# A change to a kernel

A Trainium2 kernel in raw Bass. Each change is traced through the code before it is run; then its result is given, and at the end why.

## The inputs

From the reference program:

~~~python
D_MODEL = 1024
BATCH = 1
SEQ = 128
DEPTH = 1
DEC_BATCH = 1
DEC_SEQ = 1024
PAST_LEN = 128
GRID_W = 64
POS_BASE = 10000.0
EPS = 1e-6
N_MOD = 6
N_DIR = 2
D_MIX = D_MODEL
D_ML = D_MIX // 2
N_ML_HEADS = 4
ML_HEAD = D_ML // N_ML_HEADS
ML_CHUNK = 64
N_GATE = N_DIR * 2 * N_ML_HEADS
D_RG = D_MIX - D_ML
N_RG_BLOCKS = 8
RG_BLOCK = D_RG // N_RG_BLOCKS
RG_C = 8.0
CONV_W = 4
CONV_PAD_LEFT = 2
D_IN = 4 * D_ML + N_GATE + 2 * D_RG
N_EXPERTS = 64
TOP_K = 8
N_GROUPS = 8
TOPK_GROUPS = 4
D_EXPERT = 256
D_SHARED = 256
ROUTED_SCALE = 2.5
MOE_BLOCK = 128
kernel_name = 'hybrid_mlstm_rglru_moe_diffusion_step'
~~~

The reference program's inputs, by name, type and shape:

~~~text
x_prompt: float32 [1, 128, 1024]
x_sample: float32 [1, 1024, 1024]
c: float32 [1, 1024]
state_mlstm_C: float32 [1, 1, 2, 4, 128, 128]
state_mlstm_n: float32 [1, 1, 2, 4, 128]
state_mlstm_m: float32 [1, 1, 2, 4]
state_rglru_h: float32 [1, 1, 2, 512]
c_ctx: float32 [1024]
w_ada: float32 [1, 1024, 6144]
b_ada: float32 [1, 6144]
norm1: float32 [1, 1024]
w_in: float32 [1, 1024, 3088]
mlstm_gate_bias: float32 [1, 2, 2, 4]
mlstm_norm: float32 [1, 512]
rg_conv_w: float32 [1, 4, 512]
rg_conv_b: float32 [1, 512]
rg_wa: float32 [1, 2, 8, 64, 64]
rg_ba: float32 [1, 2, 512]
rg_wx: float32 [1, 2, 8, 64, 64]
rg_bx: float32 [1, 2, 512]
rg_lambda: float32 [1, 2, 512]
rg_norm: float32 [1, 512]
w_out: float32 [1, 1024, 1024]
norm2: float32 [1, 1024]
router_w: float32 [1, 1024, 64]
router_bias: float32 [1, 64]
exp_w1: float32 [1, 64, 1024, 256]
exp_w3: float32 [1, 64, 1024, 256]
exp_w2: float32 [1, 64, 256, 1024]
shared_w1: float32 [1, 1024, 256]
shared_w3: float32 [1, 1024, 256]
shared_w2: float32 [1, 256, 1024]
norm_final: float32 [1024]
~~~

## The kernel

This version passes the check below. Parts that the changes do not touch are left out, as marked.

~~~python
from contextlib import ExitStack
import concourse.bass as bass
from concourse import mybir
F32 = mybir.dt.float32
BF16 = mybir.dt.bfloat16
F32R = mybir.dt.float32r
I32 = mybir.dt.int32
ALU = mybir.AluOpType
ACT = mybir.ActivationFunctionType
AX = mybir.AxisListType.X
P = 128
D = 1024
KT = D // P
NCTX, NLAT = 128, 1024
N = NCTX + NLAT
NT = N // P
SPANS = [(0, NCTX), (NCTX, 512), (NCTX + 512, 512)]
SEGS = [(0, NCTX), (NCTX, NLAT)]
# ... lines 19 to 25 left out
BIG = 1e30
NE, NGRP, DE = 64, 8, 256
# ... lines 28 to 43 stand in the diff
    c = np.zeros((P, C_END), np.float32)
    c[:, C_ID:C_ID + P] = np.eye(P)
    c[:, C_TRI:C_TRI + P] = p[:, None] < p[None, :]
    c[:, C_IOTA:C_IOTA + P] = p[None, :]
    c[:, C_NEGF:C_NEGF + P] = np.where(p[:, None] <= p[None, :], 0.0, -BIG)
    c[:, C_NEGB:C_NEGB + P] = np.where(p[:, None] >= p[None, :], 0.0, -BIG)
# ... lines 50 to 60 stand in the diff
    quarter = D // 4
    omega = (1.0 / (10000.0 ** (np.arange(quarter, dtype=np.float32) / np.float32(quarter)))).astype(np.float32)
    ra = np.arange(NLAT // 64, dtype=np.float32)[:, None] * omega
# ... lines 64 to 70 stand in the diff
    def __call__(self, ins):
        self.n += 1
        ins.then_inc(self.sem, 1)
        self.eng.wait_ge(self.sem, self.n)
def feat(ap):
    return ap.rearrange("(i p) -> p i", p=P)
def small_loads(a, m):
    loads = [
        (m.cst[:, :], a["consts"]),
        (m.n1row[:, :], a["norm1"].to_broadcast([P, D])),
        (m.gbias[:, :], a["mlstm_gate_bias"][0].rearrange("d g h -> h (d g)")),
        (m.mlnc[:, :], feat(a["mlstm_norm"][0])),
        (m.rgnc[:, :], feat(a["rg_norm"][0])),
        (m.convb[:, :], feat(a["rg_conv_b"][0])),
# ... lines 85 to 97 left out
class Ring:
    def __init__(self, eng, banks, done, free):
        self.eng, self.banks, self.done, self.free, self.n = eng, banks, done, free, 0
    def fill(self):
        if self.n >= len(self.banks):
            self.eng.wait_ge(self.free, self.n - len(self.banks) + 1)
        return self.banks[self.n % len(self.banks)]
    def filled(self, ins):
        ins.then_inc(self.done, 1)
        self.n += 1
    def drain(self):
        self.eng.wait_ge(self.done, self.n + 1)
        return self.banks[self.n % len(self.banks)]
    def drained(self, ins):
        ins.then_inc(self.free, 1)
        self.n += 1
# ... lines 114 to 123 left out
def stage_norm1(nc, a, m):
    with ExitStack() as ctx:
        sb = lambda name, shape, dt=F32: ctx.enter_context(nc.sbuf_tensor(name, shape, dt))
        sem = lambda name: ctx.enter_context(nc.semaphore(name))
# ... lines 128 to 155 left out
        full, free = sem("full1"), sem("free1")
        mod_row = sem("mod_row")
        dch = sem("dve_chain1")
# ... lines 159 to 248 left out
        def _(act):
# ... lines 250 to 269 left out
            for kind, t in seq:
# ... lines 271 to 287 left out
                else:
# ... lines 289 to 293 left out
                    for g in range(4):
                        ins = act.activation(m.g4[:, g, t * P:(t + 1) * P], bank[0:H, g * P:(g + 1) * P],
# ... lines 296 to 339 left out
def stage_rglru(nc, a, o, m):
    with ExitStack() as ctx:
        sb = lambda name, shape, dt=F32: ctx.enter_context(nc.sbuf_tensor(name, shape, dt))
        sem = lambda name: ctx.enter_context(nc.semaphore(name))
# ... lines 344 to 347 left out
        xc, tr, ti, aa, sq, hb = (sb(f"rg_{n}", [P, N]) for n in ("xc", "tr", "ti", "aa", "sq", "hb"))
        rows = sb("rows", [P, 2, N])
# ... lines 350 to 360 left out
        full, free = sem("full2"), sem("free2")
        dch, ach, pch = sem("dve_chain2"), sem("act_chain2"), sem("pool_chain2")
# ... lines 363 to 373 left out
        starts = [0, NCTX + 3]
        block = ctx.enter_context(nc.Block())
# ... lines 376 to 381 stand in the diff
                sp.dma_start(wg[g % NWG][:, :, :], w_in[:, :, groups[g]:groups[g] + 256]).then_inc(s_win[g % NWG], 16)
                if g == 0:
# ... lines 384 to 390 left out
            sp.dma_start(o[4][0, 0].rearrange("d h -> h d"), mfin[:, :], allow_slow_non_contiguous=True).then_inc(s_out, 16)
            sp.wait_ge(dir_done, 2 * RT)
# ... lines 393 to 398 stand in the diff
            pool.memset(xrp[:, :], 0.0).then_inc(zeroed, 1)
            pool.memset(rows[:, :, :], 0.0).then_inc(zeroed, 1)
# ... lines 401 to 457 left out
        def _(act):
# ... lines 459 to 463 left out
            def xr(i):
# ... lines 465 to 468 left out
                for t0, nt in SPANS:
                    bank = ring.drain()
                    s = 0 if t0 < NCTX else 1
                    at = starts[s] + 2 + (t0 - SEGS[s][0])
# ... lines 473 to 482 left out
            for i in range(RT):
                for d in range(2):
                    for k in range(2):
                        if k == 0 and (i or d):
                            act.wait_ge(dir_done, 2 * i + d)
                        for t0, nt in SPANS:
                            bank = ring.drain()
                            dst = (tr, ti)[k]
# ... lines 491 to 543 left out
        def _(dve):
# ... lines 545 to 562 left out
            def conv_tile(i):
                dve.wait_ge(free, NJ_TILE * i + 3 - (6 if i else 0) + (extra(i)))
                for s, (t0, nt) in enumerate(SEGS):
                    for j in range(4):
                        src = xrp[:, starts[s] + j:starts[s] + j + nt]
                        wj = m.convw[:, j, i:i + 1]
                        if j == 0:
                            ins = dve.tensor_scalar(xc[:, t0:t0 + nt], src, wj, m.convb[:, i:i + 1], ALU.mult, ALU.add)
# ... lines 571 to 665 left out
def stage_mlstm(nc, a, o, m):
    with ExitStack() as ctx:
        sb = lambda name, shape, dt=F32: ctx.enter_context(nc.sbuf_tensor(name, shape, dt))
        sem = lambda name: ctx.enter_context(nc.semaphore(name))
# ... lines 670 to 674 left out
        S = sb("S", [P, 2, 2, H, P + 1])
# ... lines 676 to 682 left out
        PS, PM, PX = m.banks[2], m.banks[3], m.banks[4:8]
        full, free = sem("full3"), sem("free3")
        dch = sem("dve_chain3")
# ... lines 686 to 699 left out
        U = len(units)
# ... lines 701 to 799 left out
        def _(act):
            ring = Ring(act, m.ring, full, free)
            for mt in range(2 * H):
                dst, scale = ((qT, 1.0), (kT, float(P) ** -0.5))[mt // H]
# ... lines 804 to 809 left out
            for n in range(-1, U + 1):
                fins = sum(u[2] for u in units[:max(n, 0)])
                if n + 1 < U:
# ... lines 813 to 819 left out
                    for h in range(H):
                        ins = act.activation(kw[:, h, :], bank[:, h * P:(h + 1) * P], ACT.Copy, scale=m.cols[:, j, 1, h:h + 1])
# ... lines 822 to 829 left out
                if n >= 1 and units[n - 1][2]:
                    c = units[n - 1][1]
                    bank = ring.drain()
                    for h in range(H):
                        ins = act.activation(m.yT[:, h, c * P:(c + 1) * P], bank[:, h * P:(h + 1) * P], ACT.Copy,
                                             scale=m.mlnc[:, h:h + 1])
                    ring.drained(ins)
                if 0 <= n < U and units[n][2]:
# ... lines 838 to 841 left out
                    for h in range(H):
                        ins = act.activation(sqs[:, :], hbuf[:, c, h, :], ACT.Square, accum_out=ss[:, h:h + 1])
# ... lines 844 to 846 left out
        def _(dve):
            link = Chain(dve, dch)
            fins = 0
            first = 3 * 2 * H + NT
            for n in range(-1, U + 1):
                if n + 1 < U:
# ... lines 853 to 857 left out
                    for h in range(H):
                        ins = dve.scalar_tensor_tensor(eb[(n + 1) % 2][:, h, :], PM[:, h * P:(h + 1) * P],
                                                       m.cols[:, j, 0, h:h + 1], m.neg[d], ALU.add, ALU.add)
                    ins.then_inc(logw, 1)
                if 0 <= n < U:
# ... lines 863 to 865 left out
                    for h in range(H):
                        ins = dve.tensor_scalar(nd[:, h, :], px(4 + h), m.cols[:, j, 2, h:h + 1], None, ALU.mult)
                    link(ins)
                    for h in range(H):
                        ins = dve.tensor_tensor(nd[:, h, :], nd[:, h, :], px(h), ALU.add)
                    link(ins)
                    for h in range(H):
                        st = S[:, seq, d, h, :]
                        ins = dve.scalar_tensor_tensor(st, st, m.decb[:, h, d, c:c + 1], px(8 + h), ALU.mult, ALU.add)
# ... lines 875 to 892 left out
                if 0 <= n < U and units[n][2]:
# ... lines 894 to 899 left out
                    hb = hbuf[:, c, :, :]
                    jobs = first + (min(n + 2, U)) + sum(u[2] for u in units[:n + 1]) + sum(u[2] for u in units[:max(n - 1, 0)])
                    dve.wait_ge(free, jobs)
                    link(dve.scalar_tensor_tensor(hb, ob[:, :, :], 1.0, hb, ALU.add, ALU.mult))
                    dve.tensor_tensor(hb, hb, rs[:, :].unsqueeze(2).to_broadcast([P, H, P]), ALU.mult).then_inc(y_ready, 1)
                    dve.wait_ge(y_ready, fins)
def stage_route(nc, a, m):
    with ExitStack() as ctx:
        sb = lambda name, shape, dt=F32: ctx.enter_context(nc.sbuf_tensor(name, shape, dt))
        sem = lambda name: ctx.enter_context(nc.semaphore(name))
# ... lines 910 to 919 left out
        sc, sbias, work, chosen = (sb(f"rt_{n}", [P, NE]) for n in ("sc", "sb", "work", "chosen"))
        ex = [sb(f"rt_ex{j}", [P, NE]) for j in range(2)]
        top = sb("rt_top", [P, NGRP, 8])
# ... lines 923 to 933 stand in the diff
        s_wo, s_in, s_x = sem("ld_wo"), sem("ld_route"), [sem(f"ld_x2_{j}") for j in range(2)]
# ... lines 935 to 940 left out
        def _(sp):
# ... lines 942 to 946 left out
            def store(t):
                rows = slice(t * P, (t + 1) * P)
                sp.wait_ge(x2_new, t + 1)
                sp.dma_start(m.x2[rows, :], x[t % 2][:, :]).then_inc(s_x2[t % 2], 16)
                sp.wait_ge(hn_new, t + 1)
                sp.dma_start(m.hn2[rows, :], hn[t % 2][:, :]).then_inc(s_hn[t % 2], 16)
# ... lines 953 to 955 left out
            for s in range(2):
                for dst, part in ((gate, 2), (shift, 3), (scale, 4)):
                    sp.dma_start(dst[s][:, :], m.mods[s:s + 1, part * D:(part + 1) * D].to_broadcast([P, D])).then_inc(s_in, 16)
                    n_in += 1
            sp.dma_start(n2row[:, :], a["norm2"].to_broadcast([P, D])).then_inc(s_in, 16)
            sp.dma_start(rw[:, :, :], a["router_w"][0].rearrange("(k p) n -> p k n", p=P)).then_inc(s_in, 16)
            sp.dma_start(rbias[:, :], a["router_bias"].to_broadcast([P, NE])).then_inc(s_in, 16)
# ... lines 963 to 972 left out
        def _(pool):
            pool.memset(zero[:, :], 0.0).then_inc(zero_set, 1)
            pool.wait_ge(zero_set, 1)
            pool.wait_ge(mixed, 2)
            for t in range(ROWS // P):
# ... lines 978 to 983 stand in the diff
            def mix(t):
# ... lines 985 to 1000 left out
            for t in range(NT):
# ... lines 1002 to 1011 left out
                pe.wait_ge(free, ring.n)
# ... lines 1013 to 1019 left out
            pe.wait_ge(picked, NT + 1)
# ... lines 1021 to 1027 stand in the diff
        def _(act):
# ... lines 1029 to 1035 stand in the diff
                    act.wait_ge(x2_sq, t)
                act.activation(sq[:, :], x[t % 2][:, :], ACT.Square, accum_out=ss[:, t:t + 1]).then_inc(x2_sq, 1)
                for half in range(2):
                    bank = ring.drain()
                    ring.drained(act.activation(hT[t % 2][:, 4 * half:4 * half + 4, :],
# ... lines 1041 to 1044 left out
                ring.drained(act.activation(ex[t % 2][:, :], bank[:, 0:NE], ACT.Exp, scale=-1.0))
                if t >= 1:
                    place_out(t - 1)
            place_out(NT - 1)
# ... lines 1049 to 1055 stand in the diff
            link(dve.tensor_copy(trib[:, :], m.tri))
            link(dve.tensor_copy(onesb[:, :], m.ones))
# ... lines 1058 to 1063 left out
            def residual(t):
# ... lines 1065 to 1067 left out
                if t >= 2:
                    dve.wait_ge(s_hn[t % 2], 16 * (t // 2))
                    dve.wait_ge(full, jobs(t - 2) + 2)
                h = hn[t % 2]
                for half in range(2):
                    c = slice(half * 512, (half + 1) * 512)
                    ins = dve.tensor_tensor(h[:, c], m.banks[2 + 2 * (t % 2) + half][:, :], gate[s][:, c], ALU.mult)
# ... lines 1075 to 1083 left out
            def jobs(t):
                return 3 * t + max(t - 1, 0)
            def pick(t):
                dve.wait_ge(free, jobs(t) + 3)
# ... lines 1088 to 1090 left out
                for g in range(NGRP):
                    ins = dve.max(top[:, g, :], sbias[:, g * 8:(g + 1) * 8])
# ... lines 1093 to 1104 left out
                mk = mask[:, t, :]
                link(dve.tensor_scalar(mk, chosen[:, :], BIG, None, ALU.is_equal))
# ... lines 1107 to 1127 stand in the diff
            link(dve.tensor_copy(nb[:, :], m.ones[:, 0:NE]))
            for j in range(1, NT):
                link(dve.scalar_tensor_tensor(nb[:, :], cnt[:, :], float(P * j), nb[:, :], ALU.is_gt, ALU.add))
            link(dve.tensor_tensor_scan(incl[:, :], m.ones[:, 0:NE], nb[:, :], 0.0, ALU.mult, ALU.add))
# ... lines 1132 to 1156 stand in the diff
        sem = lambda name: ctx.enter_context(nc.semaphore(name))
        w13 = sb("w13", [P, WSLOT, 2, KT, DE])
        w2 = sb("w2", [P, WSLOT, 2, D])
# ... lines 1160 to 1209 stand in the diff
                slot = e % WSLOT
                if r is not None:
# ... lines 1212 to 1219 left out
            def down_weights(e, r=None):
# ... lines 1221 to 1223 left out
                    p2 = wd[e]
                else:
# ... lines 1226 to 1237 stand in the diff
            def next_down(e, n, r=None):
                sp.wait_ge(down_done, ends(e - WSLOT, r))
                down_weights(e, r)
                sp.wait_ge(s_w2[e % WSLOT], 16 * n)
# ... lines 1242 to 1246 left out
            for e in range(WSLOT):
                sp.wait_ge(s_w[e], 32)
                sp.sem_inc(w_ready, 1)
# ... lines 1250 to 1265 left out
        @block.gpsimd
        def _(pool):
# ... lines 1268 to 1302 stand in the diff
            hold(gathered[0], n * 16 + 32)
# ... lines 1304 to 1316 stand in the diff
                    pe.wait_ge(xt_low, b)
                for k in range(KT):
                    mm = pe.transpose(b_turn[k // 4][:, (k % 4) * P:(k % 4 + 1) * P], xg[j][:, k:D:KT], m.ident)
# ... lines 1320 to 1327 stand in the diff
                    pe.wait_ge(h_done, b)
                (xh, xl), (wh, wl) = xT[j], wup[j]
# ... lines 1330 to 1333 left out
                mm.then_inc(up_done, 1)
            def turn_h(b, j):
                pe.wait_ge(h_done, b + 2)
                for i in range(2):
                    mm = pe.transpose(b_h[:, i * P:(i + 1) * P], hb[j][:, i:DE:2], m.ident)
                mm.then_inc(ht_out, 1)
            def down(b, j):
# ... lines 1341 to 1343 left out
                pe.wait_ge(ht_ready, b + 1)
                pe.wait_ge(y_act, b + 1)
                for half in range(2):
                    for i in range(2):
                        mm = pe.matmul(b_down[half][:, :], hT[:, i, :],
                                       w2[:, bass.ds(slot, 1), i, half * 512:(half + 1) * 512].rearrange("p s n -> p (s n)"),
                                       start=(i == 0), stop=(i == 1))
# ... lines 1351 to 1367 stand in the diff
        @block.scalar
        def _(act):
            def xt(b, j):
                act.wait_ge(turned, b + 1)
                if not (isinstance(b, int) and b < 2):
                    act.wait_ge(up_done, b - 1)
                act.activation(xT[j][0][:, 0:4, :], b_turn[0][:, :].rearrange("p (k n) -> p k n", k=4), ACT.Copy)
                act.activation(xT[j][0][:, 4:8, :], b_turn[1][:, :].rearrange("p (k n) -> p k n", k=4), ACT.Copy).then_inc(xt_ready, 1)
            def silu(b, j):
                act.wait_ge(up_done, b + 1)
                if not (isinstance(b, int) and b < 2):
                    act.wait_ge(h_done, b)
                act.activation(hs[j][:, :], b_up[j][:, 0:DE], ACT.Silu).then_inc(act_done, 1)
            def ht(b):
                act.wait_ge(ht_out, b + 2)
# ... lines 1383 to 1389 stand in the diff
                e = expert(act, b)
                act.wait_ge(w_ready, e + 1)
                if not (isinstance(b, int) and b < 2):
                    act.wait_ge(up_done, b - 1)
                for half in HALVES:
                    act.activation(part13(wup[j][0], half), raw13(e % WSLOT, half), ACT.Copy).then_inc(w_high, 1)
            n = pairs(act)
            act.sem_inc(y_act, 1)
# ... lines 1398 to 1402 left out
            with act.Fori(0, n) as r:
                for u in range(2):
                    ht(r * 2 + u)
                    high(r * 2 + (u + 2), u)
                    silu(r * 2 + (u + 1), 1 - u)
                    xt(r * 2 + (u + 2), u)
# ... lines 1409 to 1448 stand in the diff
                    dve.wait_ge(up_done, b - 1)
                for i in range(2):
# ... lines 1451 to 1495 stand in the diff
        sem = lambda name: ctx.enter_context(nc.semaphore(name))
        gate = [sb(f"gate6_{s}", [P, D]) for s in range(2)]
# ... lines 1498 to 1502 left out
        dch, x_new, x_sq, y_new = (sem(n) for n in ("dve_chain6", "x3_new", "x3_sq", "y_new"))
        block = ctx.enter_context(nc.Block())
        @block.sync
        def _(sp):
            for s in range(2):
                sp.dma_start(gate[s][:, :], m.mods[s:s + 1, 5 * D:6 * D].to_broadcast([P, D])).then_inc(s_in, 16)
            sp.dma_start(nfrow[:, :], a["norm_final"].unsqueeze(0).to_broadcast([P, D])).then_inc(s_in, 16)
            for t in range(NT):
# ... lines 1511 to 1513 left out
                sp.dma_start(y[t % 3][:, :], m.yacc[t * P:(t + 1) * P, :]).then_inc(s_x[t % 3], 16)
        @block.gpsimd
        def _(pool):
            for t in range(NT):
                pool.wait_ge(y_new, t + 1)
                dst = o[0][0] if t == 0 else o[1][0, (t - 1) * P:t * P, :]
                pool.dma_start(dst, x[t % 3][:, :]).then_inc(s_out[t % 3], 16)
# ... lines 1521 to 1552 left out
def program(nc, a, o):
    m = Bag()
    with ExitStack() as ctx:
        sb = lambda name, shape, dt=F32: ctx.enter_context(nc.sbuf_tensor(name, shape, dt))
        sem = lambda name: ctx.enter_context(nc.semaphore(name))
        dram = lambda name, shape: nc.dram_tensor(name, shape, F32, kind="Internal").ap()
        m.mods, m.x1, m.x2 = dram("mods_scratch", (2, 6 * D)), dram("x1_scratch", (N, D)), dram("x2_scratch", (N, D))
        m.hn2, m.yacc = dram("hn2_scratch", (ROWS, D)), dram("yacc_scratch", (ROWS, D))
        m.banks = [ctx.enter_context(nc.psum_tensor(f"bank{j}", [P, 512], F32)) for j in range(8)]
        m.ring = m.banks[0:2]
        m.cst = sb("cst", [P, C_END])
        m.ident, m.tri, m.iota = m.cst[:, C_ID:C_ID + P], m.cst[:, C_TRI:C_TRI + P], m.cst[:, C_IOTA:C_IOTA + P]
        m.neg = [m.cst[:, C_NEGF:C_NEGF + P], m.cst[:, C_NEGB:C_NEGB + P]]
        m.sel = m.cst[0:H, C_SEL:C_SEL + H * P].rearrange("p (h t) -> p h t", h=H)
        m.ones = m.cst[:, C_ONE:C_ONE + P]
        m.epsc = m.cst[:, C_EPS:C_EPS + 1]
        m.ld = sem("ld_small")
# ... lines 1570 to 1579 stand in the diff
            m.convw, m.h0c = sbm("convw", [P, 4, RT]), sbm("h0c", [P, 2, RT])
            m.lam, m.bgate = sbm("lam", [P, 2 * RT]), sbm("bgate", [P, 2, 2, RT])
# ... lines 1582 to 1593 left out
def kernel(**inputs):
    import numpy as np
# ... lines 1596 to 1604 stand in the diff
        a[name] = nc.dram_tensor(f"in_{name}", x.shape, mybir.dt.from_np(x.dtype), kind="ExternalInput").ap()
    o = [nc.dram_tensor(f"out_{i}", s, F32, kind="ExternalOutput").ap() for i, s in enumerate(OUTPUTS)]
# ... lines 1607 to 1609 left out
~~~

## The check

Each version is built for the chip and then run in the instruction-level simulator with its race detector on. The run must end, and the outputs must be finite and agree with the reference within bounds. A version can fail by a data race, a semaphore race, a deadlock, NaN or inf, wrong values, a read of memory that it has not written, or a refusal by the build. The simulator fills memory that was never written with NaN and refuses most reads of bytes that still belong to an earlier tile. The race detector takes semaphore waits and drains, with what follows from them, as order. Queue order serves between TensorE's matmuls and transposes, except in the row-tile case below; on another engine it does not order a compute instruction's write after an earlier compute instruction's read, whatever the distance. It also counts as data races, when nothing orders them, two engines on one PSUM bank and 32-partition quadrant, reads included; two matmuls from different row tiles of one tiling mode into one bank and quadrant; and two Pool instructions in which different Q7 cores both read or both write the same 16 partitions, the cores being counted from each operand's start partition. A wait on an engine's compute instruction covers its earlier compute instructions. Most reads of SBUF or PSUM bytes last written under another tensor's name are refused, padding included.

## Change 1, to the kernel above

~~~diff
--- before.py
+++ after.py
@@ -28,16 +28,17 @@
 NX = NE + 1
 ROWS = N + P
 TABLE = 160
+NCOL = NT * (NX + 1)
 WSLOT = 3
 RS_MAGIC = 1597463007.0
 C_ID, C_TRI, C_IOTA, C_NEGF, C_NEGB = 0, P, 2 * P, 3 * P, 4 * P
 C_SEL = 5 * P
 C_ONE = C_SEL + H * P
-C_SLOT = C_ONE + P
-C_TOK = C_SLOT + 4
+C_TOK = C_ONE + P
 C_BLK = C_TOK + NT
 C_EPS = C_BLK + 2
-C_END = C_EPS + 1
+C_COL = C_EPS + 1
+C_END = C_COL + NE
 def shape_constants():
     import numpy as np
     p = np.arange(P, dtype=np.float32)
@@ -50,11 +51,9 @@
     for h in range(H):
         c[h, C_SEL + h * P:C_SEL + (h + 1) * P] = 1.0
     c[:, C_ONE:C_ONE + P] = 1.0
-    c[:, C_SLOT] = -p
-    c[:, C_SLOT + 1] = N + p
-    c[:, C_SLOT + 2] = p
     for t in range(NT):
-        c[:, C_TOK + t] = P * t - N
+        c[:, C_TOK + t] = P * t + p
+    c[:, C_COL:C_COL + NE] = NT * np.arange(NE, dtype=np.float32)[None, :] + 1.0
     c[:, C_BLK] = p
     c[:, C_EPS] = EPS
     c[:, C_BLK + 1] = P + p
@@ -64,7 +63,11 @@
     ca = np.arange(64, dtype=np.float32)[:, None] * omega
     row = np.concatenate([np.sin(ra), np.cos(ra)], -1).astype(np.float32)
     col = np.concatenate([np.sin(ca), np.cos(ca)], -1).astype(np.float32)
-    return c, row, col
+    slots = np.zeros((P, NCOL, 2), np.int32)
+    slots[:, :, 0] = N + np.arange(P, dtype=np.int32)[:, None]
+    slots[:, NT * NE:NT * NX, 0] = np.arange(P, dtype=np.int32)[:, None] + P * np.arange(NT, dtype=np.int32)[None, :]
+    slots[:, NT * NE:NT * NX, 1] = np.ones(1, np.float32).view(np.int32)[0]
+    return c, row, col, slots
 class Chain:
     def __init__(self, eng, sem):
         self.eng, self.sem, self.n = eng, sem, 0
@@ -376,6 +379,7 @@
         NJ_TILE = 3 + 12
         @block.sync
         def _(sp):
+            sp.dma_start(m.table, a["slots"]).then_inc(m.s_table, 16)
             for g in range(4):
                 if g >= NWG:
                     sp.wait_ge(win_used, g - NWG + 1)
@@ -393,6 +397,7 @@
             for d in range(2):
                 sp.dma_start(feat(o[5][0, 0, d]), fin[:, d, :], allow_slow_non_contiguous=True).then_inc(s_out, 16)
             sp.wait_ge(s_out, 48)
+            sp.wait_ge(m.s_table, 16)
         @block.gpsimd
         def _(pool):
             pool.memset(bd[:, :, :, :, :], 0.0).then_inc(zeroed, 1)
@@ -923,11 +928,20 @@
         gs, gr = sb("rt_gs", [P, 16]), sb("rt_gr", [P, 16])
         t8 = sb("rt_t8", [P, 8])
         mask = sb("mask", [P, NT, NE])
+        wts = [sb(f"wts{j}", [P, NE]) for j in range(2)]
+        rank = [sb(f"rank{j}", [P, NE]) for j in range(2)]
+        rank_i, row_i, col_i = (sb(f"{n}_i", [P, NE], I32) for n in ("rank", "row", "col"))
+        place, top_place = sb("place", [P, NE]), sb("top_place", [P, 8])
+        same = sb("same", [P, 8, NE])
+        at_slot = [sb(f"at_slot{j}", [P, 8], I32) for j in range(2)]
+        entries = [sb(f"entries{j}", [P, 8, 2], I32) for j in range(2)]
         maskb = [sb(f"maskb{j}", [P, NE], BF16) for j in range(2)]
         before = [sb(f"before{j}", [P, NE], BF16) for j in range(2)]
         trib, onesb = sb("trib", [P, P], BF16), sb("onesb", [P, P], BF16)
         nb, incl, cnt = sb("nb", [P, NE]), sb("incl", [P, NE]), sb("cnt", [P, NE])
-        blk, sh, zero = sb("blk", [P, 2]), sb("sh", [P, 1]), sb("zero", [P, D])
+        blk, first, zero = sb("blk", [P, 4]), sb("first", [P, 1]), sb("zero", [P, D])
+        s_entry, s_slots = [sem(f"st_entry{j}") for j in range(2)], sem("ld_slots")
+        slotted = sem("slotted")
         wsum = sb("wsum", [P, 1])
         full, free = sem("full4"), sem("free4")
         dch = sem("dve_chain4")
@@ -978,6 +992,16 @@
                 pool.dma_start(m.yacc[t * P:(t + 1) * P, :], zero[:, :]).then_inc(s_zero, 16)
             pool.dma_start(m.hn2[N:ROWS, :], zero[:, :]).then_inc(s_zero, 16)
             pool.wait_ge(s_zero, 16 * (ROWS // P + 1))
+            slot_rows = m.table.rearrange("p c w -> (p c) w")
+            for t in range(NT):
+                pool.wait_ge(slotted, t + 1)
+                for c in range(8):
+                    pool.indirect_dma_start(slot_rows, bass.IndirectOffsetOnAxis(ap=at_slot[t % 2][:, c:c + 1], axis=0),
+                                            entries[t % 2][:, c, :], None).then_inc(s_entry[t % 2], 16)
+            for j in range(2):
+                pool.wait_ge(s_entry[j], 128 * ((NT + 1 - j) // 2))
+            pool.dma_start(m.slots, m.table).then_inc(s_slots, 16)
+            pool.wait_ge(s_slots, 16)
         @block.tensor
         def _(pe):
             ring = Ring(pe, m.ring, full, free)
@@ -1021,7 +1045,7 @@
             ring.filled(pe.matmul(bank[:, 0:NE], onesb[:, :], before[NT % 2][:, :], start=True, stop=True))
             bank = ring.fill()
             pe.wait_ge(cnt_in, 1)
-            for j in range(2):
+            for j in range(4):
                 mm = pe.transpose(bank[0:1, j * P:(j + 1) * P], blk[:, j:j + 1], m.ident)
             ring.filled(mm)
         @block.scalar
@@ -1029,7 +1053,9 @@
             ring = Ring(act, m.ring, full, free)
             def place_out(t):
                 bank = ring.drain()
-                ring.drained(act.activation(m.dest[:, t, 0:NE], bank[:, 0:NE], ACT.Copy))
+                if t >= 2:
+                    act.wait_ge(slotted, t - 1)
+                ring.drained(act.activation(rank[t % 2][:, :], bank[:, 0:NE], ACT.Copy))
             for t in range(NT):
                 act.wait_ge(x2_new, t + 1)
                 if t >= 1:
@@ -1049,7 +1075,7 @@
             bank = ring.drain()
             ring.drained(act.activation(cnt[:, :], bank[:, 0:NE], ACT.Copy))
             bank = ring.drain()
-            ring.drained(act.activation(m.tab[:, 0:2 * P], bank[0:1, 0:2 * P], ACT.Copy))
+            ring.drained(act.activation(m.tab[:, 0:4 * P], bank[0:1, 0:4 * P], ACT.Copy))
         @block.vector
         def _(dve):
             link = Chain(dve, dch)
@@ -1107,21 +1133,36 @@
                 link(dve.tensor_tensor(sc[:, :], sc[:, :], mk, ALU.mult))
                 link(dve.reduce_sum(wsum[:, :], sc[:, :], AX))
                 link(dve.reciprocal(wsum[:, :], wsum[:, :]))
-                link(dve.tensor_scalar(sc[:, :], sc[:, :], wsum[:, :], 2.5, ALU.mult, ALU.mult))
-                for part in range(3):
-                    w = m.w3[:, t, 0:NE, part]
-                    link(dve.tensor_copy(w, sc[:, :]))
-                    if part < 2:
-                        link(dve.tensor_tensor(sc[:, :], sc[:, :], w, ALU.subtract))
+                link(dve.tensor_scalar(wts[t % 2][:, :], sc[:, :], wsum[:, :], 2.5, ALU.mult, ALU.mult))
                 if t >= 1:
                     dve.wait_ge(full, jobs(t) + 4)
                 link(dve.tensor_tensor(before[(t + 1) % 2][:, :], before[t % 2][:, :], mk, ALU.add))
                 dve.tensor_copy(maskb[t % 2][:, :], mk).then_inc(picked, 1)
+            def slots(t):
+                dve.wait_ge(free, jobs(t + 1) + 4 if t + 1 < NT else jobs(NT) + 1)
+                link(dve.tensor_copy(rank_i[:, :], rank[t % 2][:, :]))
+                link(dve.tensor_scalar(col_i[:, :], rank_i[:, :], 7, None, ALU.logical_shift_right))
+                link(dve.tensor_scalar(row_i[:, :], rank_i[:, :], P - 1, None, ALU.bitwise_and))
+                link(dve.tensor_tensor(place[:, :], col_i[:, :], m.cst[:, C_COL:C_COL + NE], ALU.add))
+                link(dve.scalar_tensor_tensor(place[:, :], row_i[:, :], float(NCOL), place[:, :], ALU.mult, ALU.add))
+                link(dve.tensor_tensor(place[:, :], place[:, :], mask[:, t, :], ALU.mult))
+                link(dve.max(top_place[:, :], place[:, :]))
+                if t >= 2:
+                    dve.wait_ge(s_entry[t % 2], 128 * (t // 2))
+                link(dve.tensor_scalar(at_slot[t % 2][:, :], top_place[:, :], -1.0, None, ALU.add))
+                link(dve.tensor_copy(entries[t % 2][:, :, 0], m.cst[:, C_TOK + t:C_TOK + t + 1].to_broadcast([P, 8])))
+                link(dve.tensor_tensor(same[:, :, :], place[:, :].unsqueeze(1).to_broadcast([P, 8, NE]),
+                                       top_place[:, :].unsqueeze(2).to_broadcast([P, 8, NE]), ALU.is_equal))
+                link(dve.tensor_tensor(same[:, :, :], same[:, :, :], wts[t % 2][:, :].unsqueeze(1).to_broadcast([P, 8, NE]), ALU.mult))
+                dve.reduce_sum(entries[t % 2][:, :, 1].bitcast(F32), same[:, :, :], AX).then_inc(slotted, 1)
+                dve.wait_ge(slotted, t + 1)
             residual(0)
             for t in range(NT):
                 if t + 1 < NT:
                     residual(t + 1)
                 pick(t)
+                if t >= 1:
+                    slots(t - 1)
             dve.tensor_copy(wsum[:, :], m.ones[:, 0:1]).then_inc(picked, 1)
             total = jobs(NT) + 1
             dve.wait_ge(free, total + 1)
@@ -1132,25 +1173,16 @@
             for j in range(2):
                 link(dve.tensor_scalar(work[:, :], incl[:, :], m.cst[:, C_BLK + j:C_BLK + j + 1], None, ALU.is_le))
                 link(dve.reduce_sum(blk[:, j:j + 1], work[:, :], AX))
+                link(dve.tensor_tensor(work[:, :], work[:, :], nb[:, :], ALU.mult))
+                link(dve.reduce_sum(first[:, :], work[:, :], AX))
+                link(dve.tensor_tensor(first[:, :], m.cst[:, C_BLK + j:C_BLK + j + 1], first[:, :], ALU.subtract))
+                link(dve.scalar_tensor_tensor(blk[:, 2 + j:3 + j], blk[:, j:j + 1], float(NT), first[:, :], ALU.mult, ALU.add))
             dve.tensor_copy(wsum[:, :], m.ones[:, 0:1]).then_inc(cnt_in, 1)
-            link(dve.tensor_tensor(nb[:, :], incl[:, :], nb[:, :], ALU.subtract))
-            link(dve.tensor_scalar(nb[:, :], nb[:, :], float(P), 1.0, ALU.mult, ALU.add))
-            ds = m.dest[:, :, 0:NE]
-            link(dve.tensor_tensor(ds, ds, nb[:, :].unsqueeze(1).to_broadcast([P, NT, NE]), ALU.add))
-            link(dve.tensor_tensor(ds, ds, mask[:, :, :], ALU.mult))
-            link(dve.tensor_scalar(ds, ds, -1.0, None, ALU.add))
-            link(dve.scalar_tensor_tensor(sh[:, :], incl[:, NE - 1:NE], float(P), m.cst[:, C_SLOT + 1:C_SLOT + 2], ALU.mult, ALU.add))
-            link(dve.tensor_scalar(m.dest[:, :, NE], m.cst[:, C_TOK:C_TOK + NT], sh[:, :], None, ALU.add))
-            link(dve.memset(m.w3[:, :, NE, :], 0.0))
-            link(dve.memset(m.w3[:, :, NE, 0:1], 1.0))
-            link(dve.tensor_copy(m.tab[:, 2 * P:2 * P + NE], incl[0:1, :]))
-            last = m.tab[:, 2 * P + NE:2 * P + NE + 1]
+            link(dve.tensor_copy(m.tab[:, 4 * P:4 * P + NE], incl[0:1, :]))
+            last = m.tab[:, 4 * P + NE:4 * P + NE + 1]
             link(dve.tensor_scalar(last, incl[0:1, NE - 1:NE], float(NT + 1), None, ALU.add))
             link(dve.tensor_scalar(last, last, 1, None, ALU.logical_shift_right))
-            for t in range(NT):
-                link(dve.tensor_copy(m.tok[:, t, 0:1], m.cst[:, C_SLOT + 2:C_SLOT + 3]))
-            link(dve.tensor_copy(m.tok[:, :, 1], m.cst[:, C_TOK:C_TOK + NT]))
-            link(dve.memset(m.tok[:, :, 2:3], 1.0))
+            slots(NT - 1)
 def stage_experts(nc, a, m):
     with ExitStack() as ctx:
         sb = lambda name, shape, dt=F32: ctx.enter_context(nc.sbuf_tensor(name, shape, dt))
@@ -1160,50 +1192,36 @@
         xg = [sb(f"xg{j}", [P, D]) for j in range(2)]
         xT = [[sb(f"xT{part}{j}", [P, KT, P], F32R) for part in "hl"] for j in range(2)]
         wup = [[sb(f"wup{part}{j}", [P, 2, KT, DE], F32R) for part in "hl"] for j in range(2)]
-        onehot = [sb(f"onehot{j}", [P, NT, P], BF16) for j in range(2)]
-        parts = [sb(f"parts{j}", [P, NT, 6], BF16) for j in range(2)]
-        base, dcol = sb("base", [P, 1]), sb("dcol", [P, NT])
-        fx = sb("fx", [P, 4])
-        idx_g, idx_s = [sb(f"idx_g{j}", [P, 1], I32) for j in range(2)], [sb(f"idx_s{j}", [P, 1], I32) for j in range(2)]
-        lst_new, lst = [sb(f"lst_new{j}", [P, 2]) for j in range(2)], [sb(f"lst{j}", [P, 2]) for j in range(2)]
+        idx_g, idx_s = [sb(f"idx_g{j}", [P, 1], I32) for j in range(2)], sb("idx_s", [P, 1], I32)
         hs, hb = [sb(f"hs{j}", [P, DE]) for j in range(2)], [sb(f"hb{j}", [P, DE]) for j in range(2)]
         hT = sb("hT5", [P, 2, P])
         y = [sb(f"y{j}", [P, D]) for j in range(2)]
-        b_list, b_turn, b_up, b_h, b_down = m.banks[0], m.banks[1:3], m.banks[3:5], m.banks[5], m.banks[6:8]
-        dch = sem("dve_chain5")
+        b_turn, b_up, b_h, b_down = m.banks[1:3], m.banks[3:5], m.banks[5], m.banks[6:8]
         s_w, s_w2 = [sem(f"ld_w{j}") for j in range(WSLOT)], [sem(f"ld_w2_{j}") for j in range(WSLOT)]
         w2_ready = sem("down_weights_in")
-        w_ready, marked, listed, fixed, turned, xt_ready, up_done, act_done, h_done = (sem(n) for n in (
-            "weights_in", "onehot_ready", "list_summed", "list_ready", "turned", "xT_ready", "up_done",
-            "silu_done", "h_ready"))
-        ht_out, ht_ready, down_done, y_act, scattered, scatter_done, copied, pool_step = (sem(n) for n in (
-            "h_turned", "hT_ready", "down_done", "y_copied", "scattered", "scatter_done", "list_kept", "pool_step"))
+        w_ready, listed, turned, xt_ready, up_done, act_done, h_done = (sem(n) for n in (
+            "weights_in", "list_copied", "turned", "xT_ready", "up_done", "silu_done", "h_ready"))
+        ht_out, ht_ready, down_done, y_act, scattered, scatter_done, pool_step = (sem(n) for n in (
+            "h_turned", "hT_ready", "down_done", "y_copied", "scattered", "scatter_done", "pool_step"))
         gathered = [sem(f"gathered{j}") for j in range(2)]
         w1 = a["exp_w1"][0].rearrange("e (p k) n -> e p k n", k=KT)
         w3 = a["exp_w3"][0].rearrange("e (p k) n -> e p k n", k=KT)
         wd = a["exp_w2"][0].rearrange("e (p j) n -> e p j n", j=2)
-        w_high, w_low1, w_low3, xt_low = (sem(n) for n in ("w_high", "w1_low", "w3_low", "xT_low"))
+        w_high, w_low, xt_low = (sem(n) for n in ("w_high", "w_low", "xT_low"))
         HALVES = [slice(0, 1), slice(1, 2)]
         block = ctx.enter_context(nc.Block())
         def entry(eng, i, hi, lo=0):
             return eng.value_load(m.tab[0:1, i], min_val=lo, max_val=hi)
         def pairs(eng):
-            return eng.value_load(m.tab[0:1, 2 * P + NE:2 * P + NE + 1], min_val=1, max_val=TABLE // 2)
+            return eng.value_load(m.tab[0:1, 4 * P + NE:4 * P + NE + 1], min_val=1, max_val=TABLE // 2)
         def raw13(slot, half):
             return w13[:, bass.ds(slot, 1), half, :, :].rearrange("p s w k n -> p (s w) (k n)")
         def part13(w, half):
             return w[:, half, :, :].rearrange("p w k n -> p w (k n)")
-        def low_part(eng, b, j, i, done):
-            e = expert(eng, b)
-            eng.wait_ge(w_ready, e + 1)
-            if not (isinstance(b, int) and b < 2):
-                eng.wait_ge(up_done, b - 1)
-            eng.wait_ge(w_high, 2 * b + (i + 1))
-            half = HALVES[i]
-            eng.tensor_tensor(part13(wup[j][1], half), raw13(e % WSLOT, half),
-                              part13(wup[j][0], half).bitcast(F32), ALU.subtract).then_inc(done, 1)
         def expert(eng, b):
             return entry(eng, bass.ds(b, 1), NE)
+        def column(eng, b):
+            return entry(eng, bass.ds(b + 2 * P, 1), NCOL - 1)
         @block.sync
         def _(sp):
             def up_weights(e, r=None):
@@ -1226,12 +1244,11 @@
                     p2 = a["shared_w2"][0].rearrange("(p j) n -> p j n", j=2)
                 sp.dma_start(w2[:, e % WSLOT, :, :], p2).then_inc(s_w2[e % WSLOT], 16)
             def ends(e, r=None):
-                at = 2 * P + e
+                at = 4 * P + e
                 return entry(sp, slice(at, at + 1) if r is None else bass.ds(r * WSLOT + at, 1), TABLE, 1)
             def next_up(e, n, r=None):
                 before = ends(e - WSLOT, r)
-                sp.wait_ge(w_low1, before)
-                sp.wait_ge(w_low3, before)
+                sp.wait_ge(w_low, 2 * before)
                 up_weights(e, r)
                 sp.wait_ge(s_w[e % WSLOT], 32 * n)
                 sp.sem_inc(w_ready, 1)
@@ -1268,35 +1285,34 @@
             def hold(s, value):
                 pool.wait_ge(s, value)
                 pool.sem_inc(pool_step, 1)
+            def tokens(b, dst, step):
+                c = column(pool, b)
+                pool.tensor_copy(dst[:, :], m.slots[:, bass.ds(c, 1), 0:1].rearrange("p c w -> p (c w)")).then_inc(listed, 1)
+                hold(listed, step)
             def gather(b, j, first=False):
-                hold(fixed, b + 1)
+                tokens(b, idx_g[j], b + 1 if isinstance(b, int) and b < 4 else 2 * b - 3)
                 if not first:
                     hold(turned, b - 1)
                 pool.indirect_dma_start(xg[j][:, :], None, m.hn2, bass.IndirectOffsetOnAxis(ap=idx_g[j][:, :], axis=0)).then_inc(gathered[j], 16)
-            def low(b, j):
-                low_part(pool, b, j, 1, w_low3)
             def scatter(b, j):
                 if not (isinstance(b, int) and b == 0):
                     hold(scattered, b * 16)
                     pool.sem_inc(scatter_done, 1)
+                tokens(b, idx_s, 2 * b + 6)
                 hold(y_act, b + 2)
-                pool.indirect_dma_start(m.yacc, bass.IndirectOffsetOnAxis(ap=idx_s[j][:, :], axis=0), y[j][:, :], None,
+                pool.indirect_dma_start(m.yacc, bass.IndirectOffsetOnAxis(ap=idx_s[:, :], axis=0), y[j][:, :], None,
                                         compute_op=ALU.add).then_inc(scattered, 16)
             n = pairs(pool)
             pool.sem_inc(scatter_done, 2)
             gather(0, 0, True)
-            low(0, 0)
             gather(1, 1, True)
-            low(1, 1)
             gather(2, 0)
             gather(3, 1)
             for u in range(2):
-                low(u + 2, u)
                 gather(u + 4, u)
                 scatter(u, u)
             with pool.Fori(1, n) as r:
                 for u in range(2):
-                    low(r * 2 + (u + 2), u)
                     gather(r * 2 + (u + 4), u)
                     scatter(r * 2 + u, u)
             hold(scattered, n * 32)
@@ -1304,13 +1320,6 @@
             hold(gathered[1], n * 16 + 32)
         @block.tensor
         def _(pe):
-            def lists(b, j):
-                pe.wait_ge(marked, b + 1)
-                if not (isinstance(b, int) and b == 0):
-                    pe.wait_ge(fixed, b)
-                for t in range(NT):
-                    mm = pe.matmul(b_list[:, 0:6], onehot[j][:, t, :], parts[j][:, t, :], start=(t == 0), stop=(t == NT - 1))
-                mm.then_inc(listed, 1)
             def turn(b, j):
                 pe.wait_ge(gathered[j], (b // 2) * 16 + 16)
                 if not (isinstance(b, int) and b == 0):
@@ -1320,8 +1329,7 @@
                 mm.then_inc(turned, 1)
             def up(b, j):
                 pe.wait_ge(w_high, 2 * (b + 1))
-                pe.wait_ge(w_low1, b + 1)
-                pe.wait_ge(w_low3, b + 1)
+                pe.wait_ge(w_low, 2 * (b + 1))
                 pe.wait_ge(xt_ready, b + 1)
                 pe.wait_ge(xt_low, b + 1)
                 if not (isinstance(b, int) and b < 2):
@@ -1351,17 +1359,12 @@
                 mm.then_inc(down_done, 1)
             n = pairs(pe)
             pe.sem_inc(ht_out, 1)
-            lists(0, 0)
-            lists(1, 1)
-            lists(2, 0)
             turn(0, 0)
-            lists(3, 1)
             turn(1, 1)
             up(0, 0)
             with pe.Fori(0, n) as r:
                 for u in range(2):
                     turn_h(r * 2 + u, u)
-                    lists(r * 2 + (u + 4), u)
                     up(r * 2 + (u + 1), 1 - u)
                     turn(r * 2 + (u + 2), u)
                     down(r * 2 + u, u)
@@ -1383,7 +1386,7 @@
                 act.activation(hT[:, :, :], b_h[:, 0:DE].rearrange("p (i n) -> p i n", i=2), ACT.Copy).then_inc(ht_ready, 1)
             def y_half(b, j):
                 act.wait_ge(down_done, b + 1)
-                act.wait_ge(copied, b + 1)
+                act.wait_ge(scatter_done, b + 1)
                 act.activation(y[j][:, 0:512], b_down[0][:, :], ACT.Copy)
                 act.activation(y[j][:, 512:1024], b_down[1][:, :], ACT.Copy).then_inc(y_act, 1)
             def high(b, j):
@@ -1409,40 +1412,21 @@
                     y_half(r * 2 + u, u)
         @block.vector
         def _(dve):
-            BODY = 8
-            def mark(b, j, link):
-                e = bass.ds(expert(dve, b), 1)
-                if not (isinstance(b, int) and b == 0):
-                    dve.wait_ge(marked, b)
-                if not (isinstance(b, int) and b < 2):
-                    dve.wait_ge(listed, b - 1)
-                link(dve.tensor_scalar(dcol[:, :], m.dest[:, :, e].rearrange("p t e -> p (t e)"), base[:, :], None, ALU.subtract))
-                link(dve.tensor_scalar(base[:, :], base[:, :], float(P), None, ALU.add))
-                link(dve.tensor_copy(parts[j][:, :, 3:6], m.w3[:, :, e, :].rearrange("p t e w -> p (t e) w")))
-                dve.tensor_tensor(onehot[j][:, :, :], m.iota.unsqueeze(1).to_broadcast([P, NT, P]),
-                                  dcol[:, :].unsqueeze(2).to_broadcast([P, NT, P]), ALU.is_equal).then_inc(marked, 1)
-            def fix(b, j, link):
-                dve.wait_ge(listed, b + 1)
-                link(dve.tensor_copy(fx[:, 0:3], b_list[:, 0:3]))
-                link(dve.scalar_tensor_tensor(fx[:, 0:1], fx[:, 2:3], m.cst[:, C_SLOT:C_SLOT + 1], fx[:, 0:1], ALU.mult, ALU.add))
-                link(dve.scalar_tensor_tensor(lst_new[j][:, 0:1], fx[:, 1:2], m.cst[:, C_SLOT + 1:C_SLOT + 2], fx[:, 0:1], ALU.add, ALU.add))
-                link(dve.reduce_sum(lst_new[j][:, 1:2], b_list[:, 3:6], AX))
-                if not (isinstance(b, int) and b < 2):
-                    dve.wait_ge(gathered[j], (b // 2) * 16)
-                dve.tensor_copy(idx_g[j][:, :], lst_new[j][:, 0:1]).then_inc(fixed, 1)
-            def keep(b, j, link):
-                link(dve.tensor_copy(lst[j][:, :], lst_new[j][:, :]))
-            def rows(b, j):
-                dve.wait_ge(scatter_done, b + 1)
-                dve.tensor_copy(idx_s[j][:, :], lst[j][:, 0:1]).then_inc(copied, 1)
-                dve.wait_ge(copied, b + 1)
             def hidden(b, j):
                 dve.wait_ge(act_done, b + 1)
                 if not (isinstance(b, int) and b < 2):
                     dve.wait_ge(ht_out, b)
-                dve.scalar_tensor_tensor(hb[j][:, :], hs[j][:, :], lst[j][:, 1:2], b_up[j][:, DE:2 * DE], ALU.mult, ALU.mult).then_inc(h_done, 1)
+                weight = m.slots[:, bass.ds(column(dve, b), 1), 1:2].rearrange("p c w -> p (c w)").bitcast(F32)
+                dve.scalar_tensor_tensor(hb[j][:, :], hs[j][:, :], weight, b_up[j][:, DE:2 * DE], ALU.mult, ALU.mult).then_inc(h_done, 1)
             def low(b, j):
-                low_part(dve, b, j, 0, w_low1)
+                e = expert(dve, b)
+                dve.wait_ge(w_ready, e + 1)
+                if not (isinstance(b, int) and b < 2):
+                    dve.wait_ge(up_done, b - 1)
+                for i, half in enumerate(HALVES):
+                    dve.wait_ge(w_high, 2 * b + (i + 1))
+                    dve.tensor_tensor(part13(wup[j][1], half), raw13(e % WSLOT, half),
+                                      part13(wup[j][0], half).bitcast(F32), ALU.subtract).then_inc(w_low, 1)
             def x_low(b, j):
                 dve.wait_ge(xt_ready, b + 1)
                 if not (isinstance(b, int) and b < 2):
@@ -1451,45 +1435,18 @@
                     ins = dve.tensor_tensor(xT[j][1][:, 4 * i:4 * i + 4, :], b_turn[i][:, :].rearrange("p (k n) -> p k n", k=4),
                                             xT[j][0][:, 4 * i:4 * i + 4, :].bitcast(F32), ALU.subtract)
                 ins.then_inc(xt_low, 1)
-            link = Chain(dve, dch)
             dve.sem_inc(h_done, 1)
-            link(dve.memset(base[:, :], 0.0))
-            for j in range(2):
-                link(dve.tensor_copy(parts[j][:, :, 0:3], m.tok[:, :, :]))
-            mark(0, 0, link)
-            mark(1, 1, link)
-            for j in range(2):
-                fix(j, j, link)
-                keep(j, j, link)
-                mark(j + 2, j, link)
             low(0, 0)
             x_low(0, 0)
-            fix(2, 0, link)
-            mark(4, 0, link)
-            fix(3, 1, link)
             x_low(1, 1)
             low(1, 1)
             hidden(0, 0)
-            done = link.n
             n = pairs(dve)
             with dve.Fori(0, n) as r:
-                inner = LoopChain(dve, dch, done, r, 2 * BODY)
                 for u in range(2):
-                    rows(r * 2 + u, u)
-                    keep(r * 2 + (u + 2), u, inner)
-                    fix(r * 2 + (u + 4), u, inner)
                     low(r * 2 + (u + 2), u)
-                    mark(r * 2 + (u + 5), 1 - u, inner)
                     hidden(r * 2 + (u + 1), 1 - u)
                     x_low(r * 2 + (u + 2), u)
-                assert inner.n == 2 * BODY
-class LoopChain:
-    def __init__(self, eng, sem, before, it, per):
-        self.eng, self.sem, self.before, self.it, self.per, self.n = eng, sem, before, it, per, 0
-    def __call__(self, ins):
-        self.n += 1
-        ins.then_inc(self.sem, 1)
-        self.eng.wait_ge(self.sem, self.it * self.per + (self.before + self.n))
 def stage_final(nc, a, o, m):
     with ExitStack() as ctx:
         sb = lambda name, shape, dt=F32: ctx.enter_context(nc.sbuf_tensor(name, shape, dt))
@@ -1570,10 +1527,10 @@
         m.modst = [sem(f"st_mod{j}") for j in range(2)]
         shared = sb("shared", [P, 2 * N])
         m.mn = shared[0:H, :].rearrange("p (d n) -> p d n", d=2)
-        nd_, nw = NT * NX, (NT * NX * 3 + 1) // 2
-        m.dest = shared[:, 0:nd_].rearrange("p (t e) -> p t e", t=NT)
-        m.w3 = shared[:, nd_:nd_ + nw].bitcast(BF16)[:, 0:NT * NX * 3].rearrange("p (t e w) -> p t e w", t=NT, e=NX)
-        m.tab, m.tok = sb("tab", [1, 2 * P + NE + 4], I32), sb("tok", [P, NT, 3], BF16)
+        m.slots = shared[:, 0:2 * NCOL].bitcast(I32).rearrange("p (c w) -> p c w", w=2)
+        m.table = nc.dram_tensor("slot_table", (P, NCOL, 2), I32, kind="Internal").ap()
+        m.s_table = sem("st_table")
+        m.tab = sb("tab", [1, 4 * P + NE + 4], I32)
         with ExitStack() as mixer:
             sbm = lambda name, shape, dt=F32: mixer.enter_context(nc.sbuf_tensor(name, shape, dt))
             m.mlnc, m.rgnc, m.convb = sbm("mlnc", [P, H]), sbm("rgnc", [P, RT]), sbm("convb", [P, RT])
@@ -1596,9 +1553,9 @@
     from concourse import bacc
     from concourse.bass_utils import run_bass_kernel_spmd
     nc = bacc.Bacc("TRN2", target_bir_lowering=False, num_devices=1)
-    consts, pos_row, pos_col = shape_constants()
+    consts, pos_row, pos_col, slots = shape_constants()
     data = {name: np.ascontiguousarray(inputs[name]) for name in INPUTS}
-    data.update(consts=consts, pos_row=pos_row, pos_col=pos_col)
+    data.update(consts=consts, pos_row=pos_row, pos_col=pos_col, slots=slots)
     arrays, a = {}, {}
     for name, x in data.items():
         arrays[f"in_{name}"] = x
~~~

### Trace

1. The hunks in order:
- Constants: `C_SLOT` goes, `C_COL` arrives, `NCOL` = 9·66 = 594, and an int32 `slots` array [128, 594, 2] is built.
- stage_rglru: SP copies `a["slots"]` to DRAM `m.table` on `m.s_table`.
- stage_route buffers: `wts`, `rank`, `place`, `same`, `at_slot`, `entries`, a four-column `blk`, semaphores `s_entry`, `slotted`, `s_slots`.
- stage_route Pool: eight indirect scatters per tile, then a load of `m.slots`.
- stage_route PE, ACT, DVE: four transposes, `rank` copies, `slots(t)`, block columns.
- stage_experts: the one-hot lists go; Pool `tokens` fills `idx_g[j]` and a single `idx_s`; `low` moves wholly to DVE on `w_low`; `hidden` reads weights from `m.slots`.
- program: `m.slots` is a view of `shared`, and `m.tab` has 580 entries.

2. Table initialisation. SP increments `m.s_table` by 16 and waits 16 before its block ends, so the table is written before routing. `shared` has 2·1152 = 2304 words and the view needs 1188. `a["slots"]` enters through `data.update`. Every slot has a default: row N+p with weight 0, and columns 576 to 584 hold the nine shared-expert token blocks with weight 1.0.

3. Placement arithmetic. For rank 300 in expert 5: col 2, row 44, place = 45 + 1 + 2 + 44·594 = 26184, and `at_slot` is 26183. The maximum, 127·594 + 575 = 76013, is exact in fp32. Ranks within an expert differ, so no two entries name one row. Masked experts give 0, chosen ones at least 1, so `dve.max` returns the eight chosen, and `same` matches one expert per place. `entries[:, :, 1].bitcast(F32)` keeps a four-byte element and preserves the weight bits.

4. Route counts. `jobs(t)` = 3t + max(t−1, 0). `slots(0)` waits `jobs(1) + 4` = 7: three drains of tile 0, three of tile 1, then `place_out(0)`. `slots(7)` waits 35, and `slots(8)` waits `jobs(9) + 1` = 36. `place_out(2)` waits `slotted` 1, which `slots(0)` supplies after `pick(1)`; it therefore cannot wait on itself. `wts[0]` is rewritten by `pick(2)` after `slots(0)`.

5. Does `entries[t % 2]` change under a scatter? For t = 2, DVE waits `s_entry[0]` at 128 = 8·16, all of tile 0. Tile 2's increments follow `slotted` 3, so no later increment can fill that count. At the end Pool waits 640 and 512, for five and four tiles, then loads `m.slots` and waits 16. The eight concurrent scatters write distinct 8-byte rows; separation by actual index is what makes this safe.

6. Block table. Transposes fill 4·128 = 512 columns, one bank. All four `blk` columns are written before `cnt_in`. Block g gives expert e and column 9e + (g − first). Past `total`, e = 64 and column = 576 + g − total. The furthest gather is block 2n+3, at most total + 13, hence column 589 of 593. ACT writes `tab` 0 to 511 and DVE writes from 512, apart.

7. Expert pipeline without lists. Could `low` on DVE deadlock? `low(0)`, `x_low(0)` free `up(0)`; `low(1)` gives `w_low` 4; `hidden(0)` follows `silu(0)`. In the loop `low(2)` waits `up_done` 1 and `w_high` 5, 6; ACT reaches `high(2)` after `ht(0)`, which needs `hidden(0)` only. SP waits `2 * before`, matching two increments per block. `y_half(b)` at `scatter_done` b+1 has scatters 0 to b−2 landed, so `y[j]` is free. No cycle appears.

8. `listed` values. Gathers 0 to 3 wait 1, 2, 3, 4. Then `gather(4)` waits 5, `scatter(0)` 6, `gather(5)` 7, `scatter(1)` 8; in r = 1, `gather(6)` waits 9 and `scatter(2)` 10. Each `2 * b - 3` and `2 * b + 6` agrees. `idx_s` is rewritten after `hold(scattered, b * 16)`, so its previous scatter has landed.

9. What now protects `idx_g[j]`? The removed `fix` held `dve.wait_ge(gathered[j], (b // 2) * 16)` before writing it. The new `gather` calls `tokens(b, idx_g[j], ...)` first and `hold(turned, b - 1)` second. Trip b = 2: Pool issues gather(0) with `ap=idx_g[0]`, makes `idx_g[1]`, waits `listed` 2, issues gather(1), then writes `idx_g[0]` at once. No wait on `gathered[0]` or `turned` has passed. Trip b = 5: the last facts known are `turned` 3 from `gather(4)` and `y_act` 2 from `scatter(0)`, whose `down(0)` follows `turn(2)`. Gather(3), which uses `idx_g[1]`, is signalled by `turn(3)`, later. Trips b = 3 and b = 4 repeat this.

10. Does `hold(listed, ...)` close it? That wait covers Pool's earlier engine instructions. The Trainium skill's DMA page states that SWDGE descriptors are generated by Q7 cores, and that a DMA's order is given by its full completion increment. If the index read counts as Pool issue work, the intervening `listed` wait covers it; if it counts as the DMA's own read, nothing orders the write after it. Queue order does not serve.

11. Remaining operand: `hidden` takes a [P, 1] scalar from `m.slots` at a register offset. It is a float32 view of written SBUF bytes, and nothing printed forbids the register.

12. Weighing. Counts, indices and ranges close. The open place is the early rewrite of `idx_g[j]`, where the removed completion wait has no replacement; it stands open at b = 2, 3, 4 and 5. A data race is the likeliest first failure, with a pass possible if index reads are charged to Pool at issue.

Verdict before the run: it fails with a data race (chance of passing: 46 in 100).

### Result

The version failed with a data race.

~~~text
RaceCondition: Single-core race (core 0)
WRITE(idx_g0) without proper synchronization with prior op READ(idx_g0) that updates gathered0 to 16, but this WRITE only waited on gathered0 >= 0.
Prior Instruction I-6873 :  PL DMACopy out=[dt.float32@xg0_set:[[1024, 128], [1, 1024]]] in=[dt.float32@hn2_scratch_set:[[1024, 1280], [1, 1024]], dt.int32@idx_g0_set:[[1, 128], [1, 1]], R[Pool_last_index_6871]] queue=qPoolDynamic mode=Copy oob_is_err=True cce_op=AluOpType.bypass single_packet=False ant_dge_precooked=False  update:S[gathered0]+=16
Current Instruction I-6904 :  PL TensorCopy out=[dt.int32@idx_g0_set:[[1, 128], [1, 1]]] in=[dt.int32@shared_set:R[Pool_tmp_6909][[2304, 128], [1, 1]]]  update:S[list_copied]++1
~~~

## Trying a fix

Step 9 found it. I-6873 is `gather(0)`, which reads `idx_g0` and raises `gathered0` to 16; I-6904 is the `TensorCopy` of `tokens` for b = 2, having waited only on `gathered0 >= 0`. The write needs the completion of gather b - 2 first, for both `idx_g` buffers.

~~~diff
--- before.py
+++ after.py
@@ -1291,7 +1291,7 @@
                 hold(listed, step)
             def gather(b, j, first=False):
-                tokens(b, idx_g[j], b + 1 if isinstance(b, int) and b < 4 else 2 * b - 3)
                 if not first:
                     hold(turned, b - 1)
+                tokens(b, idx_g[j], b + 1 if isinstance(b, int) and b < 4 else 2 * b - 3)
                 pool.indirect_dma_start(xg[j][:, :], None, m.hn2, bass.IndirectOffsetOnAxis(ap=idx_g[j][:, :], axis=0)).then_inc(gathered[j], 16)
             def scatter(b, j):
~~~

`turned` at b - 1 follows `turn(b - 2)`, which itself waited for `gathered[j]` at (b // 2) * 16, the full completion of gather b - 2. The index write now comes after that. The `listed` and `pool_step` counts stay, and the gather already needed this wait, so no cycle is added. `idx_s` already waits on `scattered`. What remains is a second fault later in the expert loop, or wrong values, hidden by the early stop. Chance of passing: 86 in 100.

The patched version passed the check.

The run bears out that holding `turned` at b - 1 before `tokens` removes the race, with no second fault in the check; the patched version was not run on a chip. It is a cure: the last gather through the same buffer has ended before its indices change. What it gives up is the overlap of the index copy with `turn(b - 2)`. A `gathered[j]` wait before `tokens`, with `hold(turned, b - 1)` left after it, should keep that overlap (not run).

## Why change 1 failed

The rule that decides is the message's: the index read belongs to the indirect DMA, so a write to the index buffer must follow the increment that this DMA makes on completion. Before the change, `fix` held `dve.wait_ge(gathered[j], (b // 2) * 16)` ahead of its write.

Whether a chip would be harmed is unclear: the DMA page has SWDGE descriptors generated on Q7 cores, and neither run here shows when a chip reads the index column.

The trace in hindsight. The forecast was right, and for the real cause. Step 9 decided it, by setting the removed wait against the new order in `gather` and running b = 2, the trip that the message shows. Its claim that the gap recurs also recounts: before b = 3, 4 and 5 nothing waited for covers gathers 1, 2 and 3.

The patched version's pass bears out the weighing in step 12 that the early rewrite was the open place.

Step 10 left open who reads the index; the message settles it for this check: the DMACopy reads it.

To carry over. Before any engine rewrites a buffer that a DMA reads, its index buffer included, check that a wait for the earlier DMA's completion stands before the rewrite, directly or through a semaphore that follows from it. Where the writer is the engine that issues the DMA, a wait on that engine's own copies does not cover the DMA's read in this checker.
